# A change to a kernel

A Trainium2 kernel in Tile. Each change is traced through the code before it is run; then its result is given, and at the end why.

## The inputs

From the reference program:

~~~python
D_MODEL = 1024
BATCH = 1
SEQ = 2048
DEPTH = 1
CHUNK = 64
Q_BLOCK = 128
EPS = 1e-6
MLA_HEADS = 8
QK_NOPE_DIM = 64
QK_ROPE_DIM = 32
V_HEAD_DIM = 128
Q_LORA_RANK = 384
KV_LORA_RANK = 256
MLA_WIDTH = MLA_HEADS * V_HEAD_DIM
ROPE_THETA = 10000.0
GMLP_GROUPS = 8
GMLP_GROUP_DIM = 128
GMLP_WIDTH = GMLP_GROUPS * GMLP_GROUP_DIM
SPATIAL_BLOCK = 128
D_MIX = MLA_WIDTH + GMLP_WIDTH
IN_SPLITS = (
    Q_LORA_RANK,
    KV_LORA_RANK,
    QK_ROPE_DIM,
    MLA_WIDTH,
    GMLP_WIDTH,
    GMLP_WIDTH,
    GMLP_WIDTH,
)
D_IN = sum(IN_SPLITS)
kernel_name = "hybrid_gmlp_mla_parallel_heads"
_first_inputs = setup_inputs
_narrow_inputs = setup_inputs
~~~

The reference program's inputs, by name, type and shape:

~~~text
x: float32 [1, 2048, 1024]
norm_in_g: float32 [1024]
w_in: float32 [1024, 4768]
q_norm_g: float32 [384]
w_uq: float32 [384, 768]
kv_norm_g: float32 [256]
w_ukv: float32 [256, 1536]
gmlp_ln_g: float32 [1024]
gmlp_ln_b: float32 [1024]
w_spatial: float32 [8, 128, 128]
b_spatial: float32 [8, 128]
out_norm_mla_g: float32 [1024]
out_norm_gmlp_g: float32 [1024]
w_out: float32 [2048, 1024]
final_norm_g: float32 [1024]
~~~

## The kernel

This version passes the check below. Parts that the changes do not touch are left out, as marked.

~~~python
import math
from contextlib import ExitStack
import concourse.bass as bass
import concourse.tile as tile
from concourse import mybir
from concourse._compat import with_exitstack
F32 = mybir.dt.float32
F32R = mybir.dt.float32r
BF16 = mybir.dt.bfloat16
AF = mybir.ActivationFunctionType
ALU = mybir.AluOpType
AX = mybir.AxisListType
PSUM = bass.MemoryType.PSUM
DRAM = bass.MemoryType.DRAM
P = 128
S = 2048
D = 1024
NT = S // 512
NB = S // P
ND = D // P
H = 8
NOPE = 64
ROPE = 32
QH = NOPE + ROPE
QR = 384
KR = 256
EPS = 1e-6
SCALE = 1.0 / math.sqrt(QH)
NEG = -1.0e30
C_Q, C_KV, C_KR = 0, 384, 640
C_GM, C_U, C_V, C_GG = 672, 1696, 2720, 3744
@with_exitstack
def layer_kernel(ctx: ExitStack, tc: tile.TileContext, a: dict, out: bass.AP):
    nc = tc.nc
    cpool = ctx.enter_context(tc.tile_pool(name="cpool", bufs=1))
    dpool = ctx.enter_context(tc.tile_pool(name="dpool", bufs=1, space=DRAM))
    ident = cpool.tile([P, P], F32, name="ident")
    ones = cpool.tile([P, P], F32, name="ones")
    nc.vector.memset(ones, 1.0)
    mhalf = cpool.tile([P, NB], F32, name="mhalf")
    nc.gpsimd.memset(mhalf, -0.5)
    ssz = cpool.tile([P, NB, 8], F32, name="ssz")
    pick = cpool.tile([P, 512], F32, name="pick")
    onr = cpool.tile([8, P], F32R, name="onr")
    nc.vector.memset(onr.bitcast(F32), 1.0)
    gt_d = dpool.tile([D, S], F32, name="gt_d")
    gv_d = dpool.tile([S, D], F32, name="gv_d")
    z_d = dpool.tile([S, D], F32, name="z_d")
    ot_d = dpool.tile([D, S], F32, name="ot_d")
    h1_d = dpool.tile([S, D], F32, name="h1_d")
    qh_d = dpool.tile([H, QH, S], F32, name="qh_d")
    ql_d = dpool.tile([H, QH, S], F32, name="ql_d")
    kh_d = dpool.tile([H, QH, S], F32, name="kh_d")
    kl_d = dpool.tile([H, QH, S], F32, name="kl_d")
    vh_d = dpool.tile([S, D], F32, name="vh_d")
    vl_d = dpool.tile([S, D], F32, name="vl_d")
    def sub_hi(dst, src, hi):
        nc.vector.tensor_tensor(dst, src, hi.bitcast(F32), op=ALU.subtract)
    def rsqrt_small(dst, src, n, w):
        nc.gpsimd.tensor_scalar(dst, src, 1.0 / n, EPS, op0=ALU.mult, op1=ALU.add)
        nc.gpsimd.tensor_tensor(dst, dst, mhalf[:, :w], op=ALU.pow)
    def column_sums(ps_tile, src, out4, nm):
        pz = ps_tile([P, 4, P], f"{nm}t")
        for b in range(4):
            nc.tensor.transpose(pz[:, b, :], src[:, b * P : (b + 1) * P], ident)
        nc.vector.reduce_sum(out4, pz, axis=AX.X)
    def spread(ps_tile, rs, rh, rr, nm):
        nc.vector.tensor_copy(rh, rs[:, 8:12])
        nc.vector.tensor_copy(rs[:, 0:4], rh.bitcast(F32))
        sub_hi(rs[:, 4:8], rs[:, 8:12], rh)
        pz = ps_tile([P, 512], f"{nm}r")
        nc.tensor.transpose(pz[0:8, 0:P], rs[:, 0:8], ident)
        nc.vector.tensor_tensor(
            rr.rearrange("p (b t) -> p b t", b=4),
            pz[0:8, 0:P].unsqueeze(1).broadcast_to([8, 4, P]),
            pick[0:8, :].rearrange("p (b t) -> p b t", b=4),
            op=ALU.mult,
        )
        pz = ps_tile([P, 512], f"{nm}b")
        nc.tensor.matmul(pz, onr, rr, start=True, stop=True)
        return pz
    def passes(ps, wh, wl, xh, xl, n):
        for d in range(n):
            nc.tensor.matmul(ps, wh(d), xh(d), start=(d == 0), stop=False)
            nc.tensor.matmul(ps, wh(d), xl(d), start=False, stop=False)
            nc.tensor.matmul(ps, wl(d), xh(d), start=False, stop=(d == n - 1))
# ... lines 87 to 91 left out
    def right_pool(name, bufs, **kw):
        pools[name] = ctx.enter_context(
            tc.tile_pool(name=name, bufs=bufs, side="right", reuse_waits="tile", **kw)
        )
        return pools[name]
    def load_qh(h, j):
        qh = pools["qpool"].tile([P, 512], F32R, tag="qh", name=f"qh{h}_{j}")
        nc.sync.dma_start(out=qh[0:QH, :].bitcast(F32), in_=qh_d[h, :, j * 512 : (j + 1) * 512])
        qts[h, j] = qh
    def load_kh(h, j):
        kh = pools["kpool"].tile([P, 512], F32R, tag="kh", name=f"kh{h}_{j}")
        nc.sync.dma_start(out=kh[0:QH, :].bitcast(F32), in_=kh_d[h, :, j * 512 : (j + 1) * 512])
        nc.gpsimd.memset(kh[96:100, :].bitcast(F32), 1.0)
        khs[h, j] = kh
    def max_loads(u):
        h, j = units[u]
        load_qh(h, j)
        for c in range(j + 1):
            if (h, c) not in khs:
                load_kh(h, c)
    def max_tail(u, m, qh):
        pz = pools["ps_x"].tile([P, 512], F32, tag="px", name=f"pzm{u}")
        nc.tensor.transpose(pz[:, 0:P], m, ident)
        nc.vector.tensor_tensor(
            qh[96:100, :].rearrange("p (b t) -> p b t", b=4),
            pz[96:100, 0:P].unsqueeze(1).broadcast_to([4, 4, P]),
            pick[96:100, :].rearrange("p (b t) -> p b t", b=4),
            op=ALU.mult,
        )
    def row_maxima():
        max_loads(0)
        tail = None
        for u, (h, j) in enumerate(units):
# ... lines 125 to 129 left out
            for b in range(4):
                for c in range(j + 1):
                    w = 512 if c < j else (b + 1) * P
                    wm = max(w, 256)
                    px = pools["ps_x"].tile([P, 512], F32, tag="px", name=f"px{u}_{b}_{c}")
# ... lines 135 to 148 left out
    AHEAD = 32
    EXTRA = 16
    MIX = ()
    maxima = row_maxima()
    with ExitStack() as bs:
        def pool(name, bufs, **kw):
            return bs.enter_context(tc.tile_pool(name=name, bufs=bufs, **kw))
        ypool = pool("ypool", 2)
        wpool = pool("wpool", 3)
        spool = pool("spool", 2)
        tpool = pool("tpool", 2)
        lp = pool("lp", 2)
        up = pool("up", 2)
        early = ExitStack()
        xpool = early.enter_context(tc.tile_pool(name="xpool", bufs=2, side="right"))
        rpool = early.enter_context(tc.tile_pool(name="rpool", bufs=2, side="right"))
        ps_t = early.enter_context(tc.tile_pool(name="ps_t", bufs=3, space=PSUM, side="right"))
        ps_m = pool("ps_m", 5, space=PSUM)
        gin = xpool.tile([P, D], F32, name="gin", bufs=1)
        nc.scalar.dma_start(out=gin, in_=a["norm_in_g"].partition_broadcast(P))
        nc.scalar.dma_start(out=ident, in_=a["ident"])
        def mm_ps(nm):
            return ps_m.tile([P, 512], F32, tag="mm", name=nm)
        def pt_tile(shape, nm):
            return ps_t.tile(shape, F32, tag="pt", name=nm)
        def prep_y(t):
            yh = ypool.tile([P, ND, 512], F32R, tag="yh", name=f"yh{t}")
            yl = ypool.tile([P, ND, 512], F32R, tag="yl", name=f"yl{t}")
            for b in range(4):
                r0 = t * 512 + b * P
                if b % 2 == 0:
                    xt = xpool.tile([P, D], F32, tag="xt", name=f"xt{t}_{b}")
                else:
                    xt = rpool.tile([P, 1536], F32, tag="lh", name=f"xt{t}_{b}")[:, 0:D]
                nc.sync.dma_start(out=xt, in_=a["x"][r0 : r0 + P, :])
                st = xpool.tile([P, 2], F32, tag="st", name=f"st{t}_{b}", bufs=4)
                junk = rpool.tile([P, 1536], F32, tag="ll", name=f"xj{t}_{b}")[:, 0:D]
                nc.scalar.activation(junk, xt, AF.Square, accum_out=st[:, 0:1])
                rsqrt_small(st[:, 1:2], st[:, 0:1], D, 1)
                nc.vector.scalar_tensor_tensor(xt, xt, st[:, 1:2], gin, op0=ALU.mult, op1=ALU.mult)
                for g in range(2):
                    pt = ps_t.tile([P, 4, P], F32, tag="pt", name=f"pt{t}_{b}_{g}")
                    for i in range(4):
                        d = 4 * g + i
                        nc.tensor.transpose(pt[:, i, :], xt[:, d * P : (d + 1) * P], ident)
                    hv = yh[:, 4 * g : 4 * g + 4, b * P : (b + 1) * P]
                    nc.scalar.copy(hv, pt)
                    sub_hi(yl[:, 4 * g : 4 * g + 4, b * P : (b + 1) * P], pt, hv)
            return yh, yl
        w_order, w_tiles, last_load = [], {}, [None]
        def w_in(c0, w):
            return a["w_in"][:, c0 : c0 + w]
        for hf in range(2):
            chunks = [(f"v{c}", [w_in(C_V + 256 * c, 256)], ND) for c in range(4)]
            chunks += [("qa", [w_in(C_Q, 256)], ND), ("qb", [w_in(C_Q + 256, P)], ND)]
            chunks += [("gm0", [w_in(C_GM, 256)], ND), ("uqn", [a["w_uq"][:, 0:512]], 3)]
            chunks += [("uqr", [a["w_uq"][:, 512:1024]], 3), ("gm1", [w_in(C_GM + 256, 256)], ND)]
            chunks += [("kv", [w_in(C_KV, KR)], ND), ("ukn", [a["w_ukv"][:, 0:512]], 2)]
            chunks += [("gm2", [w_in(C_GM + 512, 256)], ND), ("ukv", [a["w_ukv"][:, 512:1536]], 2)]
            chunks += [("gm3", [w_in(C_GM + 768, 256)], ND)]
            chunks += [(f"ug{c}", [w_in(C_U + P * c, P), w_in(C_GG + P * c, P)], ND) for c in range(8)]
            w_order += [(f"{nm}_{hf}", srcs, nd) for nm, srcs, nd in chunks]
        def weights(key):
            i = [k for k, _, _ in w_order].index(key)
            for nm, srcs, nd in w_order[: i + 2]:
                if nm not in w_tiles:
                    w_tiles[nm] = load_w(srcs, nd, nm)
            return w_tiles[key]
        def load_w(srcs, nd, nm):
            width = sum(s.shape[1] for s in srcs)
            wh = wpool.tile([P, 2048], F32R, tag="wh", name=f"wh_{nm}")
            wl = wpool.tile([P, 2048], F32R, tag="wl", name=f"wl_{nm}")
# ... lines 221 to 224 left out
            for src, c in parts:
                w = min(512, src.shape[1] - c)
                step = 1024 // w
                for d0 in range(0, nd, step):
                    n = min(step, nd - d0)
                    s = spool.tile([P, 1024], F32, tag="stage", name=f"ws_{nm}_{c0}_{d0}")
# ... lines 231 to 239 left out
        def split(src, nm):
            h = lp.tile([P, 512], F32R, tag="oh", name=f"{nm}h")
            lo = lp.tile([P, 512], F32R, tag="ol", name=f"{nm}l")
            nc.scalar.copy(h, src)
            sub_hi(lo, src, h)
            return h, lo
        def latents(t, y, ws, gain, width, r, nm):
            n = len(ws)
            sq = up.tile([P, 512], F32, tag="gv", name=f"sq_{nm}{t}")
            hh = rpool.tile([P, 3, 512], F32R, tag="lh", name=f"lh_{nm}{t}")
            ll = rpool.tile([P, 3, 512], F32R, tag="ll", name=f"ll_{nm}{t}")
            for i in range(n):
                ps = mm_ps(f"lat_{nm}{t}_{i}")
                wh, wl = ws[i]
                passes(
                    ps, lambda d: wh[:, d, :], lambda d: wl[:, d, :], lambda d: y[0][:, d, :], lambda d: y[1][:, d, :], ND
                )
                g = gain[:, i : i + 1]
                nc.scalar.activation(hh[:, i, :], ps, AF.Copy, scale=g)
                nc.vector.scalar_tensor_tensor(
                    ll[:, i, :], ps, g, hh[:, i, :].bitcast(F32), op0=ALU.mult, op1=ALU.subtract
                )
                if i == 0:
                    nc.scalar.activation(sq, ps, AF.Square)
                else:
                    s1 = up.tile([P, 512], F32, tag="gv", name=f"s1_{nm}{t}_{i}")
                    nc.scalar.activation(s1, ps, AF.Square)
                    nc.vector.tensor_add(sq, sq, s1)
            rs = up.tile([P, 12], F32, tag="rs", name=f"rs_{nm}{t}")
            rh = up.tile([P, 4], F32R, tag="rh", name=f"rh_{nm}{t}")
            rr = up.tile([8, 512], F32R, tag="tg", name=f"rr_{nm}{t}", bufs=1)
            column_sums(pt_tile, sq, rs[:, 0:4], f"lss_{nm}{t}")
            nc.gpsimd.tensor_scalar(rs[:, 8:12], rs[:, 0:4], 1.0 / width, EPS, op0=ALU.mult, op1=ALU.add)
            nc.gpsimd.tensor_tensor(rs[:, 8:12], rs[:, 8:12], mhalf[:, 0:4], op=ALU.pow)
            nc.scalar.copy(r, spread(pt_tile, rs, rh, rr, f"lrs_{nm}{t}"))
            return hh, ll, r, rs
        def all_latents(ts, ys, ws, gain, width, nm):
            r = xpool.tile([P, 2, 512], F32, tag="xt", name=f"r_{nm}{ts[0]}")
            return {t: latents(t, ys[t], ws, gain, width, r[:, k, :], nm) for k, t in enumerate(ts)}
        def scaled(ps, lat, nm):
            q = up.tile([P, 512], F32, tag="gu", name=nm)
            nc.vector.tensor_mul(q, ps, lat[2])
            return q
        def up_proj(w, i, lat, n, nm):
            ps = mm_ps(nm)
            passes(
                ps,
                lambda d: w[0][:, d, i * P : (i + 1) * P],
                lambda d: w[1][:, d, i * P : (i + 1) * P],
                lambda d: lat[0][:, d, :],
                lambda d: lat[1][:, d, :],
                n,
            )
            return ps
        def stage_q(hf, ts, ys):
            c0, c1 = weights(f"qa_{hf}"), weights(f"qb_{hf}")
            ws = [tuple(c[:, :, 0:P] for c in c0), tuple(c[:, :, P:256] for c in c0), c1]
            return all_latents(ts, ys, ws, gq, QR, "q")
        def head_rows(dst, i, tok, h, lo):
            for k in range(2):
                rows = slice(64 * k, 64 * k + 64)
                nc.sync.dma_start(out=dst[0][2 * i + k, 0:NOPE, tok], in_=h[rows, :].bitcast(F32))
                nc.sync.dma_start(out=dst[1][2 * i + k, 0:NOPE, tok], in_=lo[rows, :].bitcast(F32))
        def stage_uq(hf, ts, lat, gates):
# ... lines 304 to 312 left out
            for t in ts:
                tok = slice(t * 512, (t + 1) * 512)
                cos = up.tile([P, 512], F32, tag="gv", name=f"cos{t}")
                sin = up.tile([P, 512], F32, tag="gv", name=f"sin{t}")
# ... lines 317 to 320 left out
                for i in range(2):
                    r1 = up.tile([P, 512], F32, tag="tg", name=f"r1_{t}_{i}", bufs=1)
                    r2 = up.tile([P, 512], F32, tag="z", name=f"r2_{t}_{i}", bufs=1)
# ... lines 324 to 327 left out
                    for k in range(4):
                        rows = slice(32 * k, 32 * k + 32)
                        nc.sync.dma_start(out=qh_d[4 * i + k, NOPE:QH, tok], in_=h[rows, :].bitcast(F32))
                        nc.sync.dma_start(out=ql_d[4 * i + k, NOPE:QH, tok], in_=lo[rows, :].bitcast(F32))
                    if i == 0:
                        next(gates)
        def stage_kv(hf, ts, ys):
            c = weights(f"kv_{hf}")
            ws = [tuple(m[:, :, 0:P] for m in c), tuple(m[:, :, P:256] for m in c)]
            for t in ts:
                tok = slice(t * 512, (t + 1) * 512)
                ps = mm_ps(f"kr{t}")
                for d in range(ND):
                    nc.tensor.matmul(ps, wr[:, d, :], ys[t][0][:, d, :], start=(d == 0), stop=False)
                    nc.tensor.matmul(ps, wr[:, d, :], ys[t][1][:, d, :], start=False, stop=(d == ND - 1))
                tab = up.tile([P, 512], F32, tag="gv", name=f"tab{t}")
                nc.sync.dma_start(out=tab, in_=a["tabk"][:, tok])
                r1 = up.tile([P, 512], F32, tag="tg", name=f"kr1_{t}", bufs=1)
                nc.vector.tensor_mul(r1, ps, tab)
                ps2 = ps_t.tile([P, 512], F32, tag="pt", name=f"kr2{t}")
                nc.tensor.matmul(ps2[0:ROPE, :], sel, r1, start=True, stop=True)
                h = lp.tile([P, 512], F32R, tag="oh", name=f"krh{t}")
                lo = lp.tile([P, 512], F32R, tag="ol", name=f"krl{t}")
                nc.scalar.copy(h[0:ROPE, :], ps2[0:ROPE, :])
                sub_hi(lo[0:ROPE, :], ps2[0:ROPE, :], h[0:ROPE, :])
                for dst, src in ((kh_d, h), (kl_d, lo)):
                    nc.sync.dma_start(
                        out=dst[:, NOPE:QH, tok].rearrange("h r t -> r h t"),
                        in_=src[0:ROPE, :].bitcast(F32).unsqueeze(1).broadcast_to([ROPE, H, 512]),
                    )
            return all_latents(ts, ys, ws, gkv, KR, "kv")
        def stage_ukv(hf, ts, lat, gates):
            w = weights(f"ukn_{hf}")
            for t in ts:
                tok = slice(t * 512, (t + 1) * 512)
                for i in range(4):
                    h, lo = split(scaled(up_proj(w, i, lat[t], 2, f"kn{t}_{i}"), lat[t], f"kf{t}_{i}"), f"kn{t}_{i}")
                    head_rows((kh_d, kl_d), i, tok, h, lo)
                    if i % 2 == 1:
                        next(gates)
            w = weights(f"ukv_{hf}")
            for t in ts:
                for b in range(4):
                    rows = slice(t * 512 + b * P, t * 512 + (b + 1) * P)
                    for c in range(2):
                        cols = slice(c * 512, (c + 1) * 512)
                        ps = mm_ps(f"vv{t}_{b}_{c}")
                        passes(
                            ps,
                            lambda d: lat[t][0][:, d, b * P : (b + 1) * P],
                            lambda d: lat[t][1][:, d, b * P : (b + 1) * P],
                            lambda d: w[0][:, d, cols],
                            lambda d: w[1][:, d, cols],
                            2,
                        )
                        rb = lat[t][3][:, 8 + b : 9 + b]
                        h = lp.tile([P, 512], F32R, tag="oh", name=f"vv{t}_{b}_{c}h")
                        lo = lp.tile([P, 512], F32R, tag="ol", name=f"vv{t}_{b}_{c}l")
                        nc.scalar.activation(h, ps, AF.Copy, scale=rb)
                        nc.vector.scalar_tensor_tensor(lo, ps, rb, h.bitcast(F32), op0=ALU.mult, op1=ALU.subtract)
                        nc.sync.dma_start(out=vh_d[rows, cols], in_=h.bitcast(F32))
                        nc.sync.dma_start(out=vl_d[rows, cols], in_=lo.bitcast(F32))
                    if b % 2 == 0:
                        next(gates)
        def stage_gate(hf, ts, ys):
            for c in range(4):
                w = weights(f"gm{c}_{hf}")
                for t in ts:
                    for i in range(2):
                        ps = up_proj(w, i, ys[t], ND, f"gm{t}_{c}_{i}")
                        th = tpool.tile([P, 512], F32, tag="th", name=f"gth{t}_{c}_{i}")
                        nc.scalar.activation(th, ps, AF.Tanh, scale=0.5)
                        nc.vector.scalar_tensor_tensor(th, th, 1.0, ps, op0=ALU.add, op1=ALU.mult)
                        e = 256 * c + P * i
                        nc.sync.dma_start(out=gt_d[e : e + P, t * 512 : (t + 1) * 512], in_=th)
                        yield
        def natural(w, y, t, pair, nm):
            ps = mm_ps(nm).rearrange("p (b f) -> p b f", b=2)
            for k in range(2):
                rows = slice((2 * pair + k) * P, (2 * pair + k + 1) * P)
                passes(
                    ps[:, k, :],
                    lambda d: y[0][:, d, rows],
                    lambda d: y[1][:, d, rows],
                    lambda d: w[0][:, d, :],
                    lambda d: w[1][:, d, :],
                    ND,
                )
            return ps
        def token_rows(dram, t, pair, c0, w):
            r0 = t * 512 + pair * 256
            return dram[r0 : r0 + 256, c0 : c0 + w].rearrange("(b p) f -> p b f", p=P)
        def stage_v(hf, ts, ys, stats):
            for cp in range(2):
                ws = {c: weights(f"v{c}_{hf}") for c in (2 * cp, 2 * cp + 1)}
                for t in ts:
                    for c, w in ws.items():
                        for pair in range(2):
                            ps = natural(w, ys[t], t, pair, f"v{t}_{c}_{pair}")
                            gv = tpool.tile([P, 2, 256], F32, tag="th", name=f"gv{t}_{c}_{pair}")
                            nc.scalar.activation(gv, ps, AF.Gelu)
                            for k in range(2):
                                blk = 4 * (t - ts[0]) + 2 * pair + k
                                nc.vector.bn_stats(stats[:, blk, c, :], gv[:, k, :])
                            nc.sync.dma_start(out=token_rows(gv_d, t, pair, 256 * c, 256), in_=gv)
        def stage_ug(hf, ts, ys, mv, side):
            def chunk(c, w, t, lg, lb):
                f0 = P * c
                gv = up.tile([P, 4, P], F32, tag="gv", name=f"lgv{t}_{c}")
                nc.sync.dma_start(
                    out=gv, in_=gv_d[t * 512 : (t + 1) * 512, f0 : f0 + P].rearrange("(b p) f -> p b f", p=P)
                )
                for k in range(4):
                    kk = 4 * (t - ts[0]) + k
                    nc.vector.scalar_tensor_tensor(
                        gv[:, k, :], gv[:, k, :], mv[:, kk, 0:1], lg, op0=ALU.subtract, op1=ALU.mult
                    )
                    nc.vector.scalar_tensor_tensor(
                        gv[:, k, :], gv[:, k, :], mv[:, kk, 2:3], lb, op0=ALU.mult, op1=ALU.add
                    )
                vh, vl = split(gv.rearrange("p b f -> p (b f)"), f"ln{t}_{c}")
                gu = up.tile([P, 4, P], F32, tag="gu", name=f"gu{t}_{c}")
                th = up.tile([P, 4, P], F32, tag="tg", name=f"tg{t}_{c}", bufs=1)
                for pair in range(2):
                    ps = natural(w, ys[t], t, pair, f"ug{t}_{c}_{pair}")
                    pr = slice(2 * pair, 2 * pair + 2)
                    nc.scalar.activation(gu[:, pr, :], ps[:, :, 0:P], AF.Gelu)
                    nc.scalar.activation(th[:, pr, :], ps[:, :, P:256], AF.Tanh, scale=0.5)
                    nc.vector.scalar_tensor_tensor(
                        th[:, pr, :], th[:, pr, :], 1.0, ps[:, :, P:256], op0=ALU.add, op1=ALU.mult
                    )
                sp = mm_ps(f"sp{t}_{c}")
                nc.tensor.matmul(sp, wsh[:, c, :], vh, start=True, stop=False)
                nc.tensor.matmul(sp, wsh[:, c, :], vl, start=False, stop=False)
                nc.tensor.matmul(sp, wsl[:, c, :], vh, start=False, stop=True)
                guf = gu.rearrange("p b f -> p (b f)")
                nc.vector.scalar_tensor_tensor(guf, sp, bsp[:, c : c + 1], guf, op0=ALU.add, op1=ALU.mult)
                z = up.tile([P, 4, P], F32, tag="z", name=f"z{t}_{c}", bufs=1)
                nc.gpsimd.tensor_tensor(z, gu, th, op=ALU.mult)
                for k in range(4):
                    blk = 4 * t + k
                    nc.scalar.activation(gu[:, k, :], gu[:, k, :], AF.Square, accum_out=ssz[:, blk, c : c + 1])
                nc.sync.dma_start(
                    out=z_d[t * 512 : (t + 1) * 512, f0 : f0 + P].rearrange("(b p) f -> p b f", p=P), in_=z
                )
            for cp in range(4):
                ws = {c: weights(f"ug{c}_{hf}") for c in (2 * cp, 2 * cp + 1)}
                fs = slice(2 * cp * P, (2 * cp + 2) * P)
                lg = up.tile([P, 256], F32, tag="lg", name=f"lg{ts[0]}_{cp}", bufs=1)
                lb = up.tile([P, 256], F32, tag="lb", name=f"lb{ts[0]}_{cp}", bufs=1)
                nc.sync.dma_start(out=lg, in_=a["gmlp_ln_g"][:, fs].partition_broadcast(P))
                nc.sync.dma_start(out=lb, in_=a["gmlp_ln_b"][:, fs].partition_broadcast(P))
                for t in ts:
                    for c, w in ws.items():
                        cs = slice((c % 2) * P, (c % 2 + 1) * P)
                        chunk(c, w, t, lg[:, cs], lb[:, cs])
                        if cp > 0:
                            for _ in range(3):
                                next(side, None)
        ys = {0: prep_y(0)}
        weights("v0_0")
        ys[1] = prep_y(1)
        with tc.issue_after(last_load[0].ins):
            nc.sync.dma_start(out=pick[0:8, :], in_=a["pmask"])
            nc.sync.dma_start(out=pick[96:100, :], in_=a["nmask"])
            gq = cpool.tile([P, 3], F32, name="gq")
            nc.sync.dma_start(out=gq, in_=a["q_norm_g"])
            gkv = cpool.tile([P, 2], F32, name="gkv")
            nc.sync.dma_start(out=gkv, in_=a["kv_norm_g"])
            bsp = cpool.tile([P, 8], F32, name="bsp")
            nc.sync.dma_start(out=bsp, in_=a["b_spatial"])
            sel = cpool.tile([P, ROPE], F32, name="sel")
            nc.sync.dma_start(out=sel, in_=a["sel"])
            wr = tpool.tile([P, ND, P], F32R, name="wr", bufs=1)
            s = spool.tile([P, 1024], F32, tag="stage", name="wrs")
            sv = s[:, : ND * 64].rearrange("p (d w) -> p d w", d=ND)
            nc.sync.dma_start(out=sv, in_=a["w_kr"].rearrange("(d p) w -> p d w", p=P))
            nc.scalar.copy(wr[:, :, 0:64], sv)
            sub_hi(wr[:, :, 64:128], sv, wr[:, :, 0:64])
        first = (next(maxima) for _ in range(AHEAD))
        wsh = tpool.tile([P, 8, P], F32R, name="wsh", bufs=1)
        wsl = tpool.tile([P, 8, P], F32R, name="wsl", bufs=1)
        for hf in range(2):
            ts = [2 * hf, 2 * hf + 1]
            if hf == 1:
                ys = {t: prep_y(t) for t in ts}
            stats = tpool.tile([P, 8, 4, 6], F32, tag="stats", name=f"stats{hf}", bufs=1)
            mv = tpool.tile([P, 8, 3], F32, tag="mv", name=f"mv{hf}", bufs=1)
            stage_v(hf, ts, ys, stats)
            for k in range(8):
                nc.vector.bn_aggr(mv[:, k, 0:2], stats[:, k, :, :])
            rsqrt_small(mv[:, :, 2], mv[:, :, 1], 1.0, 8)
            gates = stage_gate(hf, ts, ys)
            lat = stage_q(hf, ts, ys)
            next(gates)
            stage_uq(hf, ts, lat, gates)
            lat = stage_kv(hf, ts, ys)
            next(gates)
            stage_ukv(hf, ts, lat, gates)
            for _ in gates:
                pass
            if hf == 1:
# ... lines 530 to 534 left out
                pools["neg"] = mpool.tile([P, 64], F32, name="neg", bufs=1)
                nc.gpsimd.memset(pools["neg"], NEG)
                pools["mx"] = [mpool.tile([P, 4, 5], F32, name=f"mx{i}", bufs=1) for i in range(3)]
                for m in pools["mx"]:
                    nc.gpsimd.memset(m, NEG)
                pools["mz"] = [mpool.tile([P, P], F32, name=f"mz{i}", bufs=1) for i in range(3)]
                for m in pools["mz"]:
                    nc.gpsimd.memset(m, 0.0)
            if hf == 0:
                s = spool.tile([P, 1024], F32, tag="stage", name="wsp")
                sv = s.rearrange("p (g t) -> p g t", g=8)
                nc.sync.dma_start(out=sv, in_=a["w_spatial"].rearrange("g s t -> s g t"))
                smask = up.tile([P, P], F32, tag="z", name="smask", bufs=1)
                nc.sync.dma_start(out=smask, in_=a["smask"])
                nc.vector.tensor_mul(sv, sv, smask.unsqueeze(1).broadcast_to([P, 8, P]))
                for g in range(2):
                    pt = ps_t.tile([P, 4, P], F32, tag="pt", name=f"wspt{g}")
# ... lines 552 to 557 left out
        for _ in first:
            pass
    with ExitStack() as at:
        def pool(name, bufs, **kw):
            return at.enter_context(tc.tile_pool(name=name, bufs=bufs, reuse_waits="tile", **kw))
# ... lines 563 to 571 left out
        def pz_tile(shape, nm):
            return ps_z.tile(shape, F32, tag="pz", name=nm)
        def load_unit(h, j):
            tok = slice(j * 512, (j + 1) * 512)
            ql = vpool.tile([P, 512], F32R, tag="ql", name=f"ql{h}_{j}", bufs=3)
            nc.sync.dma_start(out=ql[0:QH, :].bitcast(F32), in_=ql_d[h, :, tok])
            qls[h, j] = ql
            for c in range(j + 1):
# ... lines 580 to 582 left out
                kl = vpool.tile([P, 512], F32R, tag="kl", name=f"kl{h}_{c}")
                nc.sync.dma_start(out=kl[0:QH, :].bitcast(F32), in_=kl_d[h, :, tok])
                kls[h, c] = kl
                vts[h, c] = [vpool.tile([P, 4, P], F32R, tag=tag, name=f"{tag}{h}_{c}") for tag in ("vh", "vl")]
# ... lines 587 to 591 left out
        def on_vector(u, nk):
            if u in MIX:
                return [kb for kb in range(nk) if kb == 1 or kb % 4 == 3]
            return range(1, nk, 2)
        def unit(u, h, j, side):
            tok = slice(j * 512, (j + 1) * 512)
            qh, ql = qts[h, j], qls[h, j]
            po = ps_o.tile([P, 512], F32, tag="po", name=f"po{u}")
            nk = 4 * j + 4
            for kb in range(nk):
# ... lines 602 to 606 left out
                ss = ps_s.tile([P, 512], F32, tag="ss", name=f"ss{u}_{kb}")
# ... lines 608 to 610 left out
                ph = ppool.tile([P, 512], F32R, tag="ph", name=f"ph{u}_{kb}")
                pl = ppool.tile([P, 512], F32R, tag="pl", name=f"pl{u}_{kb}")
# ... lines 613 to 619 left out
                if kb in on_vector(u, nk):
# ... lines 621 to 623 left out
                    if j > 0 and kb == 1:
                        av = wk.tile([P, 512], F32, tag="accv", name=f"accv{u}")
# ... lines 626 to 630 left out
                else:
                    fresh = kb == (2 if j > 0 else 0)
                    if fresh:
                        p = wk.tile([P, 512], F32, tag="accg", name=f"accg{u}")
                    else:
                        p = ppool.tile([P, 512], F32, tag="p", name=f"p{u}_{kb}", bufs=3)
# ... lines 637 to 652 left out
            if j > 0:
                nc.gpsimd.tensor_tensor(ag, ag, av, op=ALU.add)
            o = wk.tile([P, 512], F32, tag="o", name=f"o{u}")
            nc.scalar.copy(o, po)
            rs = wk.tile([P, 12], F32, tag="rs", name=f"rs{u}")
            rh = wk.tile([P, 4], F32R, tag="rh", name=f"rh{u}")
            rr = wk.tile([8, 512], F32R, tag="rr", name=f"rr{u}", bufs=1)
            column_sums(pz_tile, ag, rs[:, 0:4], f"pzs{u}")
            nc.vector.reciprocal(rs[:, 8:12], rs[:, 0:4])
            pz = spread(pz_tile, rs, rh, rr, f"pzr{u}")
            nc.vector.tensor_tensor(o, pz, o, op=ALU.mult)
            nc.sync.dma_start(out=ot_d[h * P : (h + 1) * P, tok], in_=o)
        gout = wo.tile([P, 16], F32, name="gout")
        nc.sync.dma_start(out=gout, in_=a["out_g"])
        nc.vector.tensor_scalar(gout, gout, 0.5, None, op0=ALU.mult)
        rg = wo.tile([P, NB], F32, name="rg")
        nc.vector.reduce_sum(rg, ssz, axis=AX.X)
        rsqrt_small(rg, rg, D, NB)
        def out_weights(e0):
            for e in range(e0, e0 + 8):
                s = ep.tile([P, D], F32, tag="ws", name=f"wos{e}", bufs=2)
                wh = wo.tile([P, D], F32R, tag="wh", name=f"woh{e}", bufs=8)
                wl = wo.tile([P, D], F32R, tag="wl", name=f"wol{e}", bufs=8)
                nc.sync.dma_start(out=s, in_=a["w_out"][e * P : (e + 1) * P, :])
                nc.scalar.activation(wh, s, AF.Copy, scale=gout[:, e : e + 1])
                nc.vector.scalar_tensor_tensor(
                    wl, s, gout[:, e : e + 1], wh.bitcast(F32), op0=ALU.mult, op1=ALU.subtract
                )
                yield wh, wl
        def project(pools, ws, zh, zl, r, xt, nm):
            for c in range(2):
                cs = slice(512 * c, 512 * c + 512)
                ps = pools[c % len(pools)]([P, 512], f"{nm}_{c}")
                for d in range(8):
                    h, lo = zh[d // 4][:, d % 4, :], zl[d // 4][:, d % 4, :]
                    nc.tensor.matmul(ps, h, ws[d][0][:, cs], start=(d == 0), stop=False)
                    nc.tensor.matmul(ps, h, ws[d][1][:, cs], start=False, stop=False)
                    nc.tensor.matmul(ps, lo, ws[d][0][:, cs], start=False, stop=(d == 7))
                    if d < 7:
                        yield
                nc.vector.scalar_tensor_tensor(xt[:, cs], ps, r, xt[:, cs], op0=ALU.mult, op1=ALU.add)
                yield
        def pe_tile(shape, nm):
            return ps_e.tile(shape, F32, tag="pe", name=nm)
        def px_tile(shape, nm):
            return pools["ps_x"].tile(shape, F32, tag="px", name=nm)
        def gmlp_out():
# ... lines 700 to 703 left out
            for b in range(NB):
                rows = slice(b * P, (b + 1) * P)
                zg = ep.tile([P, D], F32, tag="zg", name=f"zg{b}")
                nc.sync.dma_start(out=zg, in_=z_d[rows, :])
                xt = ep.tile([P, D], F32, tag="xt", name=f"ext{b}", bufs=2)
                nc.sync.dma_start(out=xt, in_=a["x"][rows, :])
                zh, zl = [], []
                for g in range(2):
                    zh.append(ep.tile([P, 4, P], F32R, tag="zh", name=f"zgh{b}_{g}", bufs=2))
                    zl.append(ep.tile([P, 4, P], F32R, tag="zl", name=f"zgl{b}_{g}", bufs=2))
# ... lines 714 to 729 left out
        def side():
            want = round(share[min(done[0], len(share) - 1)] * steps)
            done[0] += 1
            while done[1] < want:
                next(filler, None)
                done[1] += 1
# ... lines 736 to 739 left out
        for _ in filler:
            pass
        gfin = ep.tile([P, D], F32, tag="zg", name="gfin")
        nc.sync.dma_start(out=gfin, in_=a["final_norm_g"].partition_broadcast(P))
        ws = list(out_weights(0))
        rm = wo.tile([P, NB], F32, name="rm")
        def mla_rows(b):
            rows = slice(b * P, (b + 1) * P)
            zh, zl = [], []
            sq = ep.tile([P, 8, P], F32, tag="ws", name=f"sq{b}", bufs=2)
            for g in range(2):
                rs = slice(512 * g, 512 * (g + 1))
                zm = ppool.tile([P, 4, P], F32, tag="p", name=f"zm{b}_{g}", bufs=3)
                gm = wk.tile([P, 4, P], F32, tag="gm", name=f"gm{b}_{g}")
# ... lines 754 to 757 left out
                zh.append(vpool.tile([P, 4, P], F32R, tag="vh", name=f"zmh{b}_{g}"))
                zl.append(vpool.tile([P, 4, P], F32R, tag="vl", name=f"zml{b}_{g}"))
                nc.scalar.copy(zh[g], zm)
                sub_hi(zl[g], zm, zh[g])
            s1 = wk.tile([P, P], F32, tag="s1", name=f"s1_{b}")
# ... lines 763 to 767 left out
            xt = ep.tile([P, D], F32, tag="xt", name=f"h1{b}", bufs=2)
# ... lines 769 to 772 left out
        for n, b in enumerate(blocks):
# ... lines 774 to 777 left out
            ss = wk.tile([P, 3], F32, tag="fs", name=f"fs{b}")
            junk = ep.tile([P, D], F32, tag="ws", name=f"fj{b}", bufs=2)
# ... lines 780 to 796 left out
def _constants():
# ... lines 798 to 808 left out
    return {
        "ident": np.eye(P, dtype=np.float32),
        "cosq": np.tile(cos, (4, 1)),
        "sinq": np.tile(sin, (4, 1)),
        "tabk": np.concatenate([cos, sin, cos, sin]),
        "sel": np.tile(np.eye(ROPE, dtype=np.float32), (4, 1)),
        "smask": (q[None, :] <= q[:, None]).astype(np.float32),
        "nmask": nmask,
        "pmask": np.concatenate([-nmask, -nmask]),
    }
def kernel(**inputs):
# ... lines 820 to 822 left out
    i = {k: np.asarray(v) for k, v in inputs.items()}
    wq = i["w_uq"].reshape(QR, H, QH)
    nope, rope = wq[:, :, :NOPE].reshape(QR, H * NOPE), wq[:, :, NOPE:]
    swap = np.concatenate([rope[:, :, 16:], rope[:, :, :16]], axis=2)
    wkv = i["w_ukv"].reshape(KR, H, NOPE + P)
    kr = i["w_in"][:, C_KR : C_KR + ROPE]
    arrays = {
        "x": i["x"].reshape(S, D),
        "w_in": i["w_in"],
        "w_kr": np.concatenate([kr, kr[:, 16:], kr[:, :16]], axis=1),
        "w_uq": np.concatenate([nope, rope.reshape(QR, -1), swap.reshape(QR, -1)], axis=1),
        "w_ukv": np.concatenate([wkv[:, :, :NOPE].reshape(KR, -1), wkv[:, :, NOPE:].reshape(KR, -1)], axis=1),
        "norm_in_g": i["norm_in_g"].reshape(1, D),
        "q_norm_g": i["q_norm_g"].reshape(3, P).T,
        "kv_norm_g": i["kv_norm_g"].reshape(2, P).T,
        "gmlp_ln_g": i["gmlp_ln_g"].reshape(1, D),
        "gmlp_ln_b": i["gmlp_ln_b"].reshape(1, D),
        "w_spatial": i["w_spatial"],
        "b_spatial": i["b_spatial"].T,
        "out_g": np.concatenate([i["out_norm_mla_g"].reshape(8, P), i["out_norm_gmlp_g"].reshape(8, P)]).T,
        "w_out": i["w_out"],
        "final_norm_g": i["final_norm_g"].reshape(1, D),
        **_constants(),
    }
    arrays = {k: np.ascontiguousarray(v) for k, v in arrays.items()}
    nc = bacc.Bacc("TRN2", target_bir_lowering=False, num_devices=1)
    a = {
        k: nc.dram_tensor(f"in_{k}", v.shape, mybir.dt.from_np(v.dtype), kind="ExternalInput").ap()
        for k, v in arrays.items()
    }
    out = nc.dram_tensor("out_0", (S, D), F32, kind="ExternalOutput").ap()
# ... lines 854 to 858 left out
~~~

## The check

Each version is built for the chip and then run in the instruction-level simulator with its race detector on. The run must end, and the outputs must be finite and agree with the reference within bounds. A version can fail by a data race, a semaphore race, a deadlock, NaN or inf, wrong values, a read of memory that it has not written, or a refusal by the build. The simulator fills memory that was never written with NaN and refuses most reads of bytes that still belong to an earlier tile. Tile gives a tile its slot at its first write; tiles of one tag take their slots in the order in which the code first writes them, while other ready work may be reordered; a deadlock over slots is found when the kernel is built.

## Change 1, to the kernel above

~~~diff
--- before.py
+++ after.py
@@ -40,6 +40,7 @@
     mhalf = cpool.tile([P, NB], F32, name="mhalf")
     nc.gpsimd.memset(mhalf, -0.5)
     ssz = cpool.tile([P, NB, 8], F32, name="ssz")
+    rx = cpool.tile([P, 3, NB], F32, name="rx")
     pick = cpool.tile([P, 512], F32, name="pick")
     onr = cpool.tile([8, P], F32R, name="onr")
     nc.vector.memset(onr.bitcast(F32), 1.0)
@@ -164,9 +165,10 @@
         rpool = early.enter_context(tc.tile_pool(name="rpool", bufs=2, side="right"))
         ps_t = early.enter_context(tc.tile_pool(name="ps_t", bufs=3, space=PSUM, side="right"))
         ps_m = pool("ps_m", 5, space=PSUM)
-        gin = xpool.tile([P, D], F32, name="gin", bufs=1)
-        nc.scalar.dma_start(out=gin, in_=a["norm_in_g"].partition_broadcast(P))
+        gin = cpool.tile([P, ND], F32, name="gin")
+        nc.scalar.dma_start(out=gin, in_=a["norm_in_g"])
         nc.scalar.dma_start(out=ident, in_=a["ident"])
+        nc.scalar.dma_start(out=pick[0:8, :], in_=a["pmask"])
         def mm_ps(nm):
             return ps_m.tile([P, 512], F32, tag="mm", name=nm)
         def pt_tile(shape, nm):
@@ -174,27 +176,53 @@
         def prep_y(t):
             yh = ypool.tile([P, ND, 512], F32R, tag="yh", name=f"yh{t}")
             yl = ypool.tile([P, ND, 512], F32R, tag="yl", name=f"yl{t}")
-            for b in range(4):
-                r0 = t * 512 + b * P
-                if b % 2 == 0:
-                    xt = xpool.tile([P, D], F32, tag="xt", name=f"xt{t}_{b}")
+            xts = []
+            for g in range(4):
+                if g % 2 == 0:
+                    xt = xpool.tile([P, 1024], F32, tag="xt", name=f"xt{t}_{g}")
                 else:
-                    xt = rpool.tile([P, 1536], F32, tag="lh", name=f"xt{t}_{b}")[:, 0:D]
-                nc.sync.dma_start(out=xt, in_=a["x"][r0 : r0 + P, :])
-                st = xpool.tile([P, 2], F32, tag="st", name=f"st{t}_{b}", bufs=4)
-                junk = rpool.tile([P, 1536], F32, tag="ll", name=f"xj{t}_{b}")[:, 0:D]
-                nc.scalar.activation(junk, xt, AF.Square, accum_out=st[:, 0:1])
-                rsqrt_small(st[:, 1:2], st[:, 0:1], D, 1)
-                nc.vector.scalar_tensor_tensor(xt, xt, st[:, 1:2], gin, op0=ALU.mult, op1=ALU.mult)
-                for g in range(2):
-                    pt = ps_t.tile([P, 4, P], F32, tag="pt", name=f"pt{t}_{b}_{g}")
-                    for i in range(4):
-                        d = 4 * g + i
-                        nc.tensor.transpose(pt[:, i, :], xt[:, d * P : (d + 1) * P], ident)
-                    hv = yh[:, 4 * g : 4 * g + 4, b * P : (b + 1) * P]
-                    nc.scalar.copy(hv, pt)
-                    sub_hi(yl[:, 4 * g : 4 * g + 4, b * P : (b + 1) * P], pt, hv)
-            return yh, yl
+                    xt = rpool.tile([P, 1536], F32, tag="lh", name=f"xt{t}_{g}")[:, 0:1024]
+                xt = xt.rearrange("p (d t) -> p d t", d=2)
+                nc.sync.dma_start(
+                    out=xt,
+                    in_=a["x_t"][256 * g : 256 * g + 256, t * 512 : (t + 1) * 512].rearrange("(d p) t -> p d t", p=P),
+                )
+                for k in range(2):
+                    d = 2 * g + k
+                    nc.scalar.activation(yh[:, d, :], xt[:, k, :], AF.Copy, scale=gin[:, d : d + 1])
+                    nc.vector.scalar_tensor_tensor(
+                        yl[:, d, :],
+                        xt[:, k, :],
+                        gin[:, d : d + 1],
+                        yh[:, d, :].bitcast(F32),
+                        op0=ALU.mult,
+                        op1=ALU.subtract,
+                    )
+                xts.append(xt)
+            return yh, yl, xts
+        def prep_r(t, xts):
+            acc = up.tile([P, 512], F32, tag="gv", name=f"xa{t}")
+            for g, xt in enumerate(xts):
+                sq = rpool.tile([P, 1536], F32, tag="ll", name=f"xs{t}_{g}")[:, 0:1024]
+                sq = sq.rearrange("p (d t) -> p d t", d=2)
+                nc.scalar.activation(sq, xt, AF.Square)
+                if g == 0:
+                    nc.gpsimd.tensor_tensor(acc, sq[:, 0, :], sq[:, 1, :], op=ALU.add)
+                else:
+                    nc.gpsimd.tensor_tensor(acc, acc, sq[:, 0, :], op=ALU.add)
+                    nc.gpsimd.tensor_tensor(acc, acc, sq[:, 1, :], op=ALU.add)
+            rs = up.tile([P, 12], F32, tag="rs", name=f"rs_x{t}")
+            rh = up.tile([P, 4], F32R, tag="rh", name=f"rh_x{t}")
+            rr = up.tile([8, 512], F32R, tag="tg", name=f"rr_x{t}", bufs=1)
+            cols = slice(4 * t, 4 * t + 4)
+            column_sums(pt_tile, acc, rs[:, 0:4], f"xss{t}")
+            rsqrt_small(rs[:, 8:12], rs[:, 0:4], D, 4)
+            nc.vector.tensor_copy(rx[:, 0, cols], rs[:, 8:12])
+            nc.gpsimd.tensor_scalar(rx[:, 1, cols], rs[:, 8:12], 0.5, None, op0=ALU.mult)
+            nc.gpsimd.tensor_tensor(rx[:, 2, cols], rs[:, 8:12], rs[:, 8:12], op=ALU.mult)
+            rb = xpool.tile([P, 512], F32, tag="rb", name=f"rb{t}")
+            nc.scalar.copy(rb, spread(pt_tile, rs, rh, rr, f"xrs{t}"))
+            return rb
         w_order, w_tiles, last_load = [], {}, [None]
         def w_in(c0, w):
             return a["w_in"][:, c0 : c0 + w]
@@ -269,8 +297,10 @@
             rh = up.tile([P, 4], F32R, tag="rh", name=f"rh_{nm}{t}")
             rr = up.tile([8, 512], F32R, tag="tg", name=f"rr_{nm}{t}", bufs=1)
             column_sums(pt_tile, sq, rs[:, 0:4], f"lss_{nm}{t}")
-            nc.gpsimd.tensor_scalar(rs[:, 8:12], rs[:, 0:4], 1.0 / width, EPS, op0=ALU.mult, op1=ALU.add)
-            nc.gpsimd.tensor_tensor(rs[:, 8:12], rs[:, 8:12], mhalf[:, 0:4], op=ALU.pow)
+            cols = slice(4 * t, 4 * t + 4)
+            nc.gpsimd.tensor_tensor(rs[:, 8:12], rs[:, 0:4], rx[:, 2, cols], op=ALU.mult)
+            rsqrt_small(rs[:, 8:12], rs[:, 8:12], width, 4)
+            nc.gpsimd.tensor_tensor(rs[:, 8:12], rs[:, 8:12], rx[:, 0, cols], op=ALU.mult)
             nc.scalar.copy(r, spread(pt_tile, rs, rh, rr, f"lrs_{nm}{t}"))
             return hh, ll, r, rs
         def all_latents(ts, ys, ws, gain, width, nm):
@@ -343,6 +373,7 @@
                 tab = up.tile([P, 512], F32, tag="gv", name=f"tab{t}")
                 nc.sync.dma_start(out=tab, in_=a["tabk"][:, tok])
                 r1 = up.tile([P, 512], F32, tag="tg", name=f"kr1_{t}", bufs=1)
+                nc.vector.tensor_mul(tab, tab, ys[t][2])
                 nc.vector.tensor_mul(r1, ps, tab)
                 ps2 = ps_t.tile([P, 512], F32, tag="pt", name=f"kr2{t}")
                 nc.tensor.matmul(ps2[0:ROPE, :], sel, r1, start=True, stop=True)
@@ -395,9 +426,11 @@
                 for t in ts:
                     for i in range(2):
                         ps = up_proj(w, i, ys[t], ND, f"gm{t}_{c}_{i}")
-                        th = tpool.tile([P, 512], F32, tag="th", name=f"gth{t}_{c}_{i}")
-                        nc.scalar.activation(th, ps, AF.Tanh, scale=0.5)
-                        nc.vector.scalar_tensor_tensor(th, th, 1.0, ps, op0=ALU.add, op1=ALU.mult)
+                        gl = tpool.tile([P, 512], F32, tag="th", name=f"gl{t}_{c}_{i}", bufs=3)
+                        th = tpool.tile([P, 512], F32, tag="th", name=f"gth{t}_{c}_{i}", bufs=3)
+                        nc.vector.tensor_mul(gl, ps, ys[t][2])
+                        nc.scalar.activation(th, gl, AF.Tanh, scale=0.5)
+                        nc.vector.scalar_tensor_tensor(th, th, 1.0, gl, op0=ALU.add, op1=ALU.mult)
                         e = 256 * c + P * i
                         nc.sync.dma_start(out=gt_d[e : e + P, t * 512 : (t + 1) * 512], in_=th)
                         yield
@@ -424,10 +457,11 @@
                     for c, w in ws.items():
                         for pair in range(2):
                             ps = natural(w, ys[t], t, pair, f"v{t}_{c}_{pair}")
-                            gv = tpool.tile([P, 2, 256], F32, tag="th", name=f"gv{t}_{c}_{pair}")
-                            nc.scalar.activation(gv, ps, AF.Gelu)
+                            gv = tpool.tile([P, 2, 256], F32, tag="th", name=f"gv{t}_{c}_{pair}", bufs=3)
                             for k in range(2):
-                                blk = 4 * (t - ts[0]) + 2 * pair + k
+                                blk = 4 * t + 2 * pair + k
+                                nc.scalar.activation(gv[:, k, :], ps[:, k, :], AF.Gelu, scale=rx[:, 0, blk : blk + 1])
+                                blk -= 4 * ts[0]
                                 nc.vector.bn_stats(stats[:, blk, c, :], gv[:, k, :])
                             nc.sync.dma_start(out=token_rows(gv_d, t, pair, 256 * c, 256), in_=gv)
         def stage_ug(hf, ts, ys, mv, side):
@@ -451,8 +485,11 @@
                 for pair in range(2):
                     ps = natural(w, ys[t], t, pair, f"ug{t}_{c}_{pair}")
                     pr = slice(2 * pair, 2 * pair + 2)
-                    nc.scalar.activation(gu[:, pr, :], ps[:, :, 0:P], AF.Gelu)
-                    nc.scalar.activation(th[:, pr, :], ps[:, :, P:256], AF.Tanh, scale=0.5)
+                    for k in range(2):
+                        kk = 2 * pair + k
+                        blk = 4 * t + kk
+                        nc.scalar.activation(gu[:, kk, :], ps[:, k, 0:P], AF.Gelu, scale=rx[:, 0, blk : blk + 1])
+                        nc.scalar.activation(th[:, kk, :], ps[:, k, P:256], AF.Tanh, scale=rx[:, 1, blk : blk + 1])
                     nc.vector.scalar_tensor_tensor(
                         th[:, pr, :], th[:, pr, :], 1.0, ps[:, :, P:256], op0=ALU.add, op1=ALU.mult
                     )
@@ -484,11 +521,13 @@
                         if cp > 0:
                             for _ in range(3):
                                 next(side, None)
-        ys = {0: prep_y(0)}
-        weights("v0_0")
-        ys[1] = prep_y(1)
+        def prep(t):
+            yh, yl, xts = prep_y(t)
+            if t == 0:
+                weights("v0_0")
+            return yh, yl, prep_r(t, xts)
+        ys = {t: prep(t) for t in (0, 1)}
         with tc.issue_after(last_load[0].ins):
-            nc.sync.dma_start(out=pick[0:8, :], in_=a["pmask"])
             nc.sync.dma_start(out=pick[96:100, :], in_=a["nmask"])
             gq = cpool.tile([P, 3], F32, name="gq")
             nc.sync.dma_start(out=gq, in_=a["q_norm_g"])
@@ -510,7 +549,7 @@
         for hf in range(2):
             ts = [2 * hf, 2 * hf + 1]
             if hf == 1:
-                ys = {t: prep_y(t) for t in ts}
+                ys = {t: prep(t) for t in ts}
             stats = tpool.tile([P, 8, 4, 6], F32, tag="stats", name=f"stats{hf}", bufs=1)
             mv = tpool.tile([P, 8, 3], F32, tag="mv", name=f"mv{hf}", bufs=1)
             stage_v(hf, ts, ys, stats)
@@ -668,6 +707,7 @@
         rg = wo.tile([P, NB], F32, name="rg")
         nc.vector.reduce_sum(rg, ssz, axis=AX.X)
         rsqrt_small(rg, rg, D, NB)
+        nc.vector.tensor_mul(rg, rg, rx[:, 0, :])
         def out_weights(e0):
             for e in range(e0, e0 + 8):
                 s = ep.tile([P, D], F32, tag="ws", name=f"wos{e}", bufs=2)
@@ -828,11 +868,12 @@
     kr = i["w_in"][:, C_KR : C_KR + ROPE]
     arrays = {
         "x": i["x"].reshape(S, D),
+        "x_t": i["x"].reshape(S, D).T,
         "w_in": i["w_in"],
         "w_kr": np.concatenate([kr, kr[:, 16:], kr[:, :16]], axis=1),
         "w_uq": np.concatenate([nope, rope.reshape(QR, -1), swap.reshape(QR, -1)], axis=1),
         "w_ukv": np.concatenate([wkv[:, :, :NOPE].reshape(KR, -1), wkv[:, :, NOPE:].reshape(KR, -1)], axis=1),
-        "norm_in_g": i["norm_in_g"].reshape(1, D),
+        "norm_in_g": i["norm_in_g"].reshape(ND, P).T,
         "q_norm_g": i["q_norm_g"].reshape(3, P).T,
         "kv_norm_g": i["kv_norm_g"].reshape(2, P).T,
         "gmlp_ln_g": i["gmlp_ln_g"].reshape(1, D),
~~~

### Trace

1. The hunks in order.
 - H1: `rx = cpool.tile([P, 3, NB])`, 192 B per partition.
 - H2: `gin` moves from xpool (4096 B) to cpool as `[P, ND]`, and `pick[0:8]` is loaded early on the scalar queue.
 - H3: `prep_y` loads `x_t` feature-major. New `prep_r` uses tags gv, rs, rh, tg, ll, pt and a new xpool tag rb.
 - H4: `latents` uses `rx[:, 2]` and `rx[:, 0]`.
 - H5: `stage_kv` scales `tab` by `ys[t][2]`.
 - H6: `stage_gate` adds `gl`; tag th gets 3 slots.
 - H7: `stage_v` splits Gelu per k with a scale.
 - H8: `stage_ug` splits Gelu and Tanh per k with scales.
 - H9, H10: `prep` replaces direct calls.
 - H11: `rg` is multiplied by `rx[:, 0, :]`.
 - H12: host arrays `x_t` and a reshaped `norm_in_g`.

2. Layout of the load. `x_t` is [1024, 2048]. At g=0 the rows are 0..255, viewed as (d p), so `xt[p, k, :]` is feature 128k+p. At g=3, k=1 the feature is 768+128+p = 896+p, with d=7. The gain is `reshape(ND, P).T`, so `gin[p, d]` = g[128d+p]. The indices agree. `yh[:, d, :]` is [P, 512] with tokens in the free dimension, the layout the old transposes produced. `yl` is xt*gin − yh, the residue of the same product. A [P,1] pointer scale on ACTIVATE is what the Trainium skill's ScalarE page allows.

3. Lifetimes in `prep_y`. All four xt tiles must live until `prep_r` reads them. Do the slots suffice? g=0 and g=2 take the two xt slots; g=1 and g=3 take the two lh slots. `prep_r(0)` reads all four before `prep_y(1)` writes its first, since `prep` runs both in sequence. For t=2, the xt slots last held `r_q` and `r_kv`, and lh held the kv latents; their last readers are in `stage_ukv` of hf 0, earlier in code. No slot waits on a later instruction.

4. `prep_r`, first trip. `acc` gets sq[:,0]+sq[:,1] at g=0, then two adds at each later g, eight features-blocks in all. The ll tag has two slots for four sq tiles; each frees after the GpSimd adds. `column_sums` transposes four token blocks and reduces over features, giving `rs[p, b]` for token 128b+p. `rsqrt_small(..., D, 4)` uses `mhalf[:, :4]`. Every operand there is SBUF, which GpSimd may access. `rx` columns 4t..4t+3 receive r, 0.5r and r². Over t=0..3, columns 0..15 are filled. `spread` then overwrites rs[:, 0:8] entirely before transposing it, so no unwritten column is read.

5. Is `pick[0:8]` written before this earlier use? The new `nc.scalar.dma_start(out=pick[0:8, :], in_=a["pmask"])` precedes every `prep`, so that closes it. `ident` is loaded on the line before; `onr` is memset at the top. `up`, `weights`, `pt_tile` are all bound when `prep` first runs. `weights("v0_0")` still runs before `last_load[0].ins`; where last_load is set lies in the left-out part of `load_w`.

6. The tag rb: tiles 0 and 1 take the slots; rb2 waits for readers of rb0, in `stage_kv` and `stage_gate` of hf 0. `for _ in gates: pass` drains the generator before hf 1. In hf 1 the gates drain before the left-out lines 530-534. `stage_ug` reads `rx`, not rb.

7. `latents` algebra. y lacks r, so ps² sums to ss/r². The code forms ss_raw·r², then rsqrt of it over width plus EPS, then times r. That is exactly the factor the raw latents need, and `lat[3][:, 8+b]` carries the same value to the value projection. `scaled` uses lat[2], spread from the same columns. `stage_uq` is partly left out.

8. `stage_kv` and `stage_gate`. `tab` times rb gives the per-token factor, since the all-ones matmul fills every partition of rb. Gate: `gl = ps * rb`, then tanh(0.5 gl), then (th+1)*gl, right in all uses. Slots for th: gl0 s0, th0 s1, gl1 s2, then th1 needs s0, free after the product that reads gl0. No cycle arises. Every printed use states bufs=3.

9. `stage_v`. `natural` puts token block 2·pair+k in `ps[:, k, :]`. For t=3, pair=1, k=1, blk is 15, then 15−8=7 for stats. Could ACT read `ps[:, 0, :]` while TensorE writes `ps[:, 1, :]` in that bank? Both matmul groups come before the reads in code, and Tile serialises two engines on one bank of a tensor, so the narrower read does not overlap. In `stage_ug` the VectorE read of `ps[:, :, P:256]` follows the ACT reads by the same tracking.

10. `stage_ug` leaves `ps[:, :, P:256]` unscaled in the product. Is an r missing from z? Yes, one factor per token. `ssz` comes from gu alone, which is correctly scaled through Gelu. `tensor_mul(rg, rg, rx[:, 0, :])` restores r: both are [P, 16], column 4t+kk, and rg scales z linearly per token. The use of rg is in the left-out part of `gmlp_out`; the printed `project` takes a per-token r. The order holds, since rg is multiplied before that generator is defined.

11. Space in the early phase, bytes:
 - cpool about 4608, ypool 65536, wpool 49152, spool 8192
 - tpool 6144+4096·3+768+96 = 19296, lp 8192, up about 14528
 - xpool 8192+4096, rpool 24576

 The sum is about 206368 against about 212,800, leaving about 6,400. After the early pools close, the left side is 2272 larger than before, but the right pools' sizes are in left-out lines, so that total cannot be formed. PSUM remains 3+5 banks.

12. New engine neighbours. GpSimd chains act within each partition, so no core reads another core's partitions. VectorE pairs of SBUF inputs (such as `tab`/rb, xt/yh, th/gl, rg/rx) all start at partition 0, so no quadrant mismatch appears.

13. Weighing. No printed line yields a wrong index, a missing writer or a slot cycle. The riskiest new access is the early `spread` read of `pick[0:8]`, closed by the scalar-queue load before `prep`; next is the missing r in z, closed by the `rg` multiply. The residual doubt is space beside the unseen right pools. The forecast is a pass.

Verdict before the run: it passes the check (chance of passing: 84 in 100).

### Result

The version passed the check.

## Why change 1 passed

A near version read memory that it had not written, or went out of bounds:

~~~text
RuntimeError: Attempt to read data for sbuf tensor pick_67 (id: 11) accessed memory that's uninitialized
~~~

From that version to this one:

~~~diff
--- before.py
+++ after.py
@@ -169,4 +169,5 @@
         nc.scalar.dma_start(out=gin, in_=a["norm_in_g"])
         nc.scalar.dma_start(out=ident, in_=a["ident"])
+        nc.scalar.dma_start(out=pick[0:8, :], in_=a["pmask"])
         def mm_ps(nm):
             return ps_m.tile([P, 512], F32, tag="mm", name=nm)
@@ -528,5 +529,4 @@
         ys = {t: prep(t) for t in (0, 1)}
         with tc.issue_after(last_load[0].ins):
-            nc.sync.dma_start(out=pick[0:8, :], in_=a["pmask"])
             nc.sync.dma_start(out=pick[96:100, :], in_=a["nmask"])
             gq = cpool.tile([P, 3], F32, name="gq")
~~~

The place that could most easily have broken is `spread`. It multiplies by `pick[0:8, :]`, and change 1 moves its first call forward into `prep_r`, inside `ys = {t: prep(t) for t in (0, 1)}`.

In the near version the load `nc.sync.dma_start(out=pick[0:8, :], in_=a["pmask"])` stood after that line, under `tc.issue_after`. The read therefore preceded the only write of those rows in code order. Tile derives its RAW, WAR and WAW orderings from the traced accesses, so a write traced later gives the read nothing to wait for. The simulator named `pick_67` as uninitialized. The message does not name the reading instruction; likely it is the `tensor_tensor` in `spread` for t = 0.

The passing version issues `nc.scalar.dma_start(out=pick[0:8, :], in_=a["pmask"])` beside `ident`, before any `prep`, so the multiply waits for the DMA. The old kernel was protected because its first `spread` was in `latents`, after the late load. Rows 96 to 99 could stay late, since their printed reader is `max_tail`, run through `maxima`.

The rule, that a write must be traced before the first read, follows from Tile's dependency tracking and the code. The message confirms the breach.

On a chip. No chip run of this version is shown, and a pass in the simulator leaves that open.

The trace in hindsight. The forecast was right, and by the right cause: step 5 asked whether `pick[0:8]` is written before its earlier use and closed it with the scalar-queue load, which the near version lacked.

One clause is inexact: step 3 puts the last readers of all those tiles in `stage_ukv`, but `r_q` belongs to the latents passed to `stage_uq`; that call too is earlier in code, so the conclusion stands. Step 11's early sum recounts to 206368 of about 212,800, leaving about 6,400, and the 2272 growth is 2048 + 192 + 32. Steps 5, 7, 10 and 11 each touch left-out lines (`load_w`, `stage_uq`, `gmlp_out`, the right pools) and say so. The pass settles the doubt about space beside the right pools, and that `rg` restores the missing factor in z to within the check's bounds.

To carry over. When a change calls a shared helper earlier than before, list every constant tile the helper reads and check that each one's load is traced before the new first call.
